# A change to a kernel

A Trainium2 kernel in raw Bass. Each change is traced through the code before it is run; then its result is given, and at the end why.

## The inputs

From the reference program:

~~~python
D_MODEL = 1024
BATCH = 1
SEQ = 256
DEPTH = 2
HEAD_DIM = 64
A_HEADS = 8
B_HEADS = 4
C_HEADS = 4
A_WIDTH = A_HEADS * HEAD_DIM
B_WIDTH = B_HEADS * HEAD_DIM
C_WIDTH = C_HEADS * HEAD_DIM
MIX_WIDTH = A_WIDTH + B_WIDTH + C_WIDTH
MOBA_BLOCK = 256
MOBA_TOPK = 3
MOBA_QCHUNK = 128
RET_CHUNK = 256
MLSTM_CHUNK = 128
PAD_MULT = 256
CONV_K = 4
RMS_EPS = 1e-6
HEAD_NORM_EPS = 1e-5
ROPE_BASE = 10000.0
SPLIT_SIZES = [A_WIDTH] * 4 + [B_WIDTH] * 4 + [C_WIDTH] * 5 + [C_HEADS, C_HEADS]
N_IN = sum(SPLIT_SIZES)
DEPTH_2 = 1
GRID_W = 64
D_MIX = D_MODEL
N_Q_HEADS = 8
N_KV_HEADS = 2
GQA_GROUP = N_Q_HEADS // N_KV_HEADS
ATTN_W = N_Q_HEADS * HEAD_DIM
KV_W = N_KV_HEADS * HEAD_DIM
LRU_W = D_MIX - ATTN_W
LRU_BLOCKS = 8
LRU_BW = LRU_W // LRU_BLOCKS
LRU_C = 8.0
CONV_W = 4
CONV_PAD_L = 2
ROPE_THETA = 10000.0
ROPE_HALF = HEAD_DIM // 2
Q_BLOCK = 128
N_EXPERTS = 32
TOP_K = 4
D_FF = D_MODEL
SWIGLU_ALPHA = 1.702
SWIGLU_LIMIT = 7.0
MOE_BLOCK = 256
NORM_EPS = 1e-5
def setup_inputs(seed=0):
    out = dict(first_inputs(seed))
    for name, value in second_inputs(seed + 1).items():
        if name != "x":
            out[name + "_2"] = value
    return out
def setup_inputs(seed=0):
    import zlib
    import numpy as np
    out = dict(_drawn_inputs(seed))
    spreads = {}
    factors = {'b_gate_2': 8.0, 'b_up_2': 24.172, 'b_down_2': 8.0}
    for name, (base, spread) in spreads.items():
        noise = np.random.default_rng([zlib.crc32(name.encode()), seed]).standard_normal(out[name].shape)
        drawn = base * np.exp(spread * noise) if base else spread * noise
        out[name] = __import__('jax').numpy.asarray(drawn.astype(out[name].dtype))
    for name, factor in factors.items():
        out[name] = (out[name] * factor).astype(out[name].dtype)
    return out
~~~

## The kernel

This version passes the check below. Parts that the changes do not touch are left out, as marked.

~~~python
from contextlib import ExitStack
import numpy as np
import concourse.bass as bass
from concourse import mybir
F32 = mybir.dt.float32
BF16 = mybir.dt.bfloat16
I32 = mybir.dt.int32
U32 = mybir.dt.uint32
ALU = mybir.AluOpType
ACT = mybir.ActivationFunctionType
AX = mybir.AxisListType.X
P = 128
D = 1024
S = 256
TC = S // P
KC = D // P
HD = 64
DEPTH = 2
# ... lines 19 to 24 left out
E = 32
TOPK = 4
T = 64
SLOTS = 6
SLOT = 4096
CAUSAL = 3 * P
# ... lines 31 to 33 left out
IN_GROUPS = [(4096, 264), (3072, 512), (0, 512), (512, 512), (3584, 512),
# ... lines 35 to 38 left out
EXPERT_LOADS = [("w_gate_2", 0), ("w_up_2", 0), ("w_gate_2", 1), ("w_up_2", 1), ("w_down_2", 0), ("w_down_2", 1)]
EXPERT_TURNS = len(EXPERT_LOADS)
TR_L, PJ_L, SC_L = 16, 18, 27
ARG_L, RES_L, POW_L = 8, 11, 3
OUT_L = 4
PJ_0, OUT_0 = 5, 2
# ... lines 45 to 52 left out
def shape_constants():
    f = np.float32
    p = np.arange(P)
    t = {}
    t["ident"] = np.eye(P, dtype=f)
    t["ones"] = np.ones((P, P), f)
    swap = (p // HD) * HD + (p % HD + HD // 2) % HD
    t["swap"] = np.eye(P, dtype=f)[:, swap]
    half = HD // 2
    theta = (1.0 / (f(10000.0) ** np.linspace(0.0, 1.0, half, dtype=f))).astype(f)
    ang = (np.arange(S, dtype=f)[None, :] * theta[p % half][:, None]).astype(f)
    sign = np.where(p % HD < half, -1.0, 1.0).astype(f)
    t["ret_cos"] = np.cos(ang).astype(f)
    t["ret_sin"] = (np.sin(ang) * sign[:, None]).astype(f)
    lg = np.log(1.0 - 2.0 ** (-5.0 - np.arange(B_HEADS, dtype=f))).astype(f)
    dec = []
    for h in range(B_HEADS):
        for m0, n0, n1 in ((0, 0, 256), (128, 128, 256)):
            diff = (np.arange(n0, n1)[None, :] - (m0 + p)[:, None]).astype(f)
            dec.append(np.where(diff >= 0, np.exp(lg[h] * np.maximum(diff, 0)), 0.0) * SCALE)
    t["decay"] = np.concatenate(dec, 1).astype(f)
    dist = [(q0 + p)[:, None] - np.arange(n)[None, :] for q0, n in ((0, 128), (128, 256))]
    dist = np.concatenate(dist, 1).astype(f)
    t["dist"] = np.where(dist >= 0, dist, 1e30).astype(f)
    t["tri"] = (p[:, None] <= p[None, :]).astype(f)
    t["before"] = (p[:, None] < p[None, :]).astype(f)
    inv = (f(10000.0) ** (-np.arange(16, dtype=f) / 16)).astype(f)
    for name, fn in (("rope_cos", np.cos), ("rope_sin", np.sin)):
# ... lines 81 to 87 left out
        t[name] = np.concatenate(cols, 1)
    t["iota64"] = np.tile(np.arange(T, dtype=f), (P, 2))
    t["iota32"] = np.tile(np.arange(E, dtype=f), (P, 1))
    t["row_head"] = np.concatenate([np.repeat((p == h).astype(f)[:, None], P, 1) for h in range(C_HEADS)], 1)
    at, pos = {}, 0
    for k, v in t.items():
        at[k] = (pos, v.shape[1])
        pos += v.shape[1]
    return np.concatenate([v.astype(f) for v in t.values()], 1), at
def build(nc, ins, out):
    consts_at = ins["consts_at"]
    ctx = ExitStack()
    with ctx:
        def sb(name, shape, dt=F32):
# ... lines 102 to 108 stand in the diff
            return const[:, a:a + n]
# ... lines 110 to 124 stand in the diff
        small = sb("small", [P, 256])
        wr = sb("wr", [P, KC, E])
        mem1 = sb("mem1", [P, 8 * S])
        mem2 = sb("mem2", [P, 4 * 260])
# ... lines 129 to 141 stand in the diff
        rotB = mem3[:, 0:4 * S].rearrange("p (c s) -> p c s", c=4)
        qkC = mem3[:, 4 * S:].rearrange("p (c s) -> p c s", c=4)
        wC = mem4[:, :].rearrange("p (h n) -> p h n", h=C_HEADS)
        sB = wC
        prob = mem5[:, 0:4 * CAUSAL].rearrange("p (h n) -> p h n", h=4)
        probT = mem5[:, 4 * CAUSAL:].rearrange("p (h n) -> p h n", h=2)
        rw = mem5[0:C_HEADS, :].rearrange("p (r n) -> p r n", r=9)
        xn_flat = xn[:, :, :].rearrange("p c d -> p (c d)")
        yBC = xn_flat[:, 0:512].rearrange("p (g d) -> p g d", d=HD)
        tmp = xn_flat[:, 512:1024].rearrange("p (g d) -> p g d", d=HD)
# ... lines 152 to 157 left out
        flat2 = lambda a: a[:, :, :].rearrange("p c n -> p (c n)")
        gate = [[four(mem1[:, 0:4 * S]), four(mem1[:, 4 * S:8 * S])], [four(flat2(vA)), four(flat2(vgB))]]
        decay2 = [agT, eg]
# ... lines 161 to 163 left out
        qk = mem4[:, 0:1280].rearrange("p (c h d) -> p c h d", c=TC, h=Q_HEADS + KV_HEADS)
# ... lines 165 to 169 left out
        ao = agT
# ... lines 171 to 173 left out
            return small[:, 136 + 8 * i:144 + 8 * i]
        top_at = sb("top_at", [P, TC, 8], U32)
        n_more, n_before = sb("n_more", [P, E], I32), sb("n_before", [P, E], I32)
        at = [0]
        def piece(*shape):
            n = int(np.prod(shape))
            a = mem2[:, at[0]:at[0] + n]
            at[0] += n
            return a if len(shape) == 1 else a.rearrange("p (c n) -> p c n", c=shape[0])
        logits, mask, expL, gates, half_gates = (piece(TC, E) for _ in range(5))
# ... lines 184 to 191 stand in the diff
        xTx, yx_sb = mem5[:, 0:512], mem5[:, 512:1024]
        gT, gTx = mem5[:, 1024:1280], mem5[:, 1280:1536]
        sel = mem5[:, 1536:1664].rearrange("p (c n) -> p c n", c=TC)
        selg = mem5[:, 1664:1920].rearrange("p (c n) -> p c n", c=TC)
        bsel = mem5[:, 1920:1984]
        bank = [ctx.enter_context(nc.psum_tensor(f"bank{i}", [P, 512], F32)) for i in range(8)]
        PJ, TR, SC = bank[0:4], bank[4:6], bank[6:8]
        LB = [bank[6], bank[7], bank[4], bank[5]]
        GB, UB, YB, XS, XTB, HTB, OB = bank[0], bank[1], bank[2], bank[3], bank[4], bank[5], bank[6:8]
        x_in, consts_in = sem("x_in"), sem("consts_in")
        ident_in = sem("ident_in")
        params_in, roww_in = sem("params_in"), sem("roww_in")
        w_in_slot = [sem(f"w_in_slot{i}") for i in range(SLOTS)]
        w_used = sem("w_used")
        load_begun = sem("load_begun")
        x_ready = sem("x_ready")
        xn_ready = sem("xn_ready")
        xw_ready = sem("xw_ready")
        tr_ready, tr_used = sem("tr_ready"), sem("tr_used")
        pj_ready, pj_used = sem("pj_ready"), sem("pj_used")
        sc_ready, sc_used = sem("sc_ready"), sem("sc_used")
        out_ready = sem("out_ready")
        act_arg, act_res = sem("act_arg"), sem("act_res")
        pow_arg, pow_res = sem("pow_arg"), sem("pow_res")
        probs_ready = sem("probs_ready")
        rows_ready = sem("rows_ready")
        qkC_ready, rotB_ready = sem("qkC_ready"), sem("rotB_ready")
        yC_ready, yB_ready, agT_done = sem("yC_ready"), sem("yB_ready"), sem("agT_done")
        fills = sem("fills")
        dve_step = sem("dve_step")
        ex_step = sem("ex_step")
        xc_ready, lru_w_in, lru_w_zero = sem("xc_ready"), sem("lru_w_in"), sem("lru_w_zero")
        qk_ready, lru_ready, y2_ready = sem("qk_ready"), sem("lru_ready"), sem("y2_ready")
        bias_zero, bias_in, bdown_in, wr_in = sem("bias_zero"), sem("bias_in"), sem("bdown_in"), sem("wr_in")
        mask_ready, gates_ready, count_ready = sem("mask_ready"), sem("gates_ready"), sem("count_ready")
        out_done = sem("out_done")
        ex = {n: sem("ex_" + n) for n in
              ("sel", "xs", "xs_out", "xt", "xt_out", "gu", "gc", "eg", "h", "ht", "ht_out", "y", "y_out",
               "selg", "gt", "gt_out", "o", "acc", "pe", "dve", "act", "bsel")}
# ... lines 231 to 242 left out
        def param(dst, src):
            param_loads.append((dst, src))
# ... lines 245 to 249 left out
        for name, key, pat in (("norm1_g_2", "norm1", "(c p) -> c p"), ("conv_w_2", "conv_w", "t (c p) -> (t c) p"),
                               ("conv_b_2", "conv_b", "(c p) -> c p"), ("lru_ba_2", "ba", "d (c p) -> (d c) p"),
                               ("lru_bi_2", "bi", "d (c p) -> (d c) p"), ("lru_lam_2", "lam", "d (c p) -> (d c) p"),
                               ("attn_out_g_2", "attn_g", "(c p) -> c p"), ("lru_out_g_2", "lru_g", "(c p) -> c p"),
                               ("norm2_g_2", "norm2", "(c p) -> c p")):
            src = ins[name][0].rearrange(pat, p=P)
            param(rows[COL2[key]:COL2[key] + src.shape[0], :], src)
        param(hw_all[:, :, 0, :], ins["ret_norm_w"].partition_broadcast(P))
        param(hw_all[:, :, 1, :], ins["mlstm_norm_w"].partition_broadcast(P))
        param(qkw[:, 0, :], ins["q_norm_g_2"][0].partition_broadcast(P))
        param(qkw[:, 1, :], ins["k_norm_g_2"][0].partition_broadcast(P))
# ... lines 261 to 266 stand in the diff
            sp.dma_start(x[:, :, :], ins["x"][0].rearrange("(c p) d -> p c d", p=P)).then_inc(x_in, 16)
            for dst, src in param_loads[0::2]:
                sp.dma_start(dst, src).then_inc(params_in, 16)
            sp.wait_ge(params_in, 16 * N_PARAM_LOADS)
            def load(slot, dst, src):
                sp.dma_start(dst, src).then_inc(w_in_slot[slot], 16)
            def load_cols(slot, w, c0, n):
                load(slot, ring[:, slot, 0:KC * n].rearrange("p (k n) -> p k n", n=n),
                     w[:, c0:c0 + n].rearrange("(k p) n -> p k n", p=P))
            def slot_free(turn, l):
                if turn >= SLOTS:
                    sp.wait_ge(pj_ready, l * PJ_L + (PJ_0 + 2 * (turn - SLOTS + 1)))
                elif turn in (3, 4):
                    sp.wait_ge(out_ready, l * OUT_L + (OUT_0 - 4 + turn))
                else:
                    sp.wait_ge(pj_ready, l * PJ_L + [1, 3, 5, 0, 0, 1][turn])
                sp.sem_inc(load_begun, 1)
            with sp.Fori(0, DEPTH) as l:
                w_in = ins["w_in"][bass.ds(l, 1)].rearrange("a k n -> (a k) n")
                w_out = ins["w_out"][bass.ds(l, 1)].rearrange("a k n -> (a k) n")
                for turn in range(LAYER_TURNS - 1):
                    slot_free(turn, l)
                    if turn < len(IN_GROUPS):
                        load_cols(turn % SLOTS, w_in, *IN_GROUPS[turn])
                    else:
                        load_cols(turn % SLOTS, w_out, 512 * (turn - len(IN_GROUPS)), 512)
            for turn in range(BLOCK2_TURNS):
                slot_free(turn, DEPTH)
                if turn < len(IN2_GROUPS):
# ... lines 296 to 317 stand in the diff
        @block.gpsimd
        def _(pool):
            def load(dst, src, s):
                pool.dma_start(dst, src).then_inc(s, 16)
            load(wr[:, :, :], ins["w_router_2"][0].rearrange("(k p) n -> p k n", p=P), wr_in)
            load(roww[:, :], ins["final_norm_w"].partition_broadcast(P), roww_in)
            pool.memset(vC[:, :, :, HD:HD + 1], 1.0).then_inc(fills, 1)
            minus_half = small[:, 224:256]
            pool.memset(minus_half, -0.5).then_inc(fills, 1)
            def power(n, count):
# ... lines 328 to 331 left out
            pool.wait_ge(w_in_slot[1], 16)
            load(const[:, 2 * P:], ins["consts"][:, 2 * P:], consts_in)
            with pool.Fori(1, DEPTH * POW_L) as i:
# ... lines 335 to 343 left out
            pool.wait_ge(x_ready, 2 * DEPTH + 4)
            load(roww[:, :], ins["norm2_g_2"][0].partition_broadcast(P), roww_in)
            power2(20)
            power2(4)
            pool.wait_ge(x_ready, 2 * DEPTH + 6)
            pool.memset(bias[:, :, :], 0.0).then_inc(bias_zero, 1)
            pool.wait_ge(bias_zero, 1)
            load(bias[0:E, 0, :], ins["b_gate_2"][0], bias_in)
            load(bias[0:E, 1, :], ins["b_up_2"][0], bias_in)
            load(bdown[:, :], ins["b_down_2"][0], bdown_in)
            power2(2)
            pool.wait_ge(xn_ready, DEPTH + 2)
            load(roww[:, :], ins["final_g_2"].partition_broadcast(P), roww_in)
            power2(2)
        @block.scalar
        def _(act):
            A = nc.scalar.activation
            for dst, src in param_loads[1::2]:
                act.dma_start(dst, src).then_inc(params_in, 16)
            act.dma_start(gb_all[:, :, :], ins["gate_bias"].rearrange("l (g h) -> h l g", g=2),
# ... lines 364 to 370 stand in the diff
                    i = A(unread[:, c, :], src[:, c, :], ACT.Square, accum_out=small[:, at + c:at + 1 + c])
                i.then_inc(act_res, 1)
            with act.Fori(0, DEPTH) as l:
                def unit(u):
                    act.wait_ge(pj_ready, l * PJ_L + (PJ_0 + u + 1))
                    return PJ[u % 4]
                def used(i):
                    i.then_inc(pj_used, 1)
                def arg(n):
                    act.wait_ge(act_arg, l * ARG_L + n)
# ... lines 381 to 390 left out
                squares(x_ready, 2 * l, x, xn)
# ... lines 392 to 402 left out
                for c in range(2):
                    b = unit(4 + c)
                    used(A(qkA[:, 2 * c:2 * c + 2, :], b[:, :].rearrange("p (c s) -> p c s", c=2), ACT.Copy, scale=SCALE))
                    if c == 0:
                        arg(3)
                        result(A(eg[:, :, :], qkC[:, :, :], ACT.Tanh, scale=0.5))
# ... lines 409 to 422 left out
                for c in range(TC):
                    b = unit(10 + c)
                    used(A(vA[:, c, :], b[:, :], ACT.Copy))
                softmax_exp(1)
                act.wait_ge(qkC_ready, l + 1)
                for c in range(2):
                    b = unit(12 + c)[:, :].rearrange("p (c s) -> p c s", c=2)
                    A(agT[:, 2 * c:2 * c + 2, :], b, ACT.Copy)
                    used(A(eg[:, 2 * c:2 * c + 2, :], b, ACT.Tanh, scale=0.5))
# ... lines 432 to 435 left out
                for c in range(TC):
                    b = unit(16 + c)
                    A(vgB[:, c, :], b[:, :], ACT.Copy)
                    used(A(eB[:, c, :], b[:, 256:512], ACT.Tanh, scale=0.5))
# ... lines 440 to 455 left out
            squares(x_ready, 2 * DEPTH, x, mem3[:, :].rearrange("p (c d) -> p c d", c=TC))
            squares(xw_ready, 0, xn, mem1[:, :].rearrange("p (c d) -> p c d", c=TC), 66)
# ... lines 458 to 500 left out
            for dst, src in ((sqL, gate[0][0]), (sqA, ao)):
                arg2()
                A(dst[:, :, :], src[:, :, :], ACT.Square).then_inc(act_res, 1)
            squares(x_ready, 2 * DEPTH + 4, x, xn)
# ... lines 505 to 508 left out
            act.sem_inc(ex["y_out"], 1)
            act.wait_ge(ex["xs"], 1)
            by_chunk = lambda a: a.rearrange("q (p c) -> q c p", c=4)
            as_chunks = lambda a: a.rearrange("q (c p) -> q c p", c=4)
            A(as_chunks(xs_sb), by_chunk(XS[:, :]), ACT.Copy).then_inc(ex["xs_out"], 1)
            act.wait_ge(count_ready, 2)
            with act.Fori(0, E) as e:
                first = act.value_load(n_before[0:1, bass.ds(e, 1)], min_val=0, max_val=16)
                more = act.value_load(n_more[0:1, bass.ds(e, 1)], min_val=0, max_val=3)
                with act.If(more > 0):
                    with act.Fori(0, more) as b:
                        j = first + b
                        pe_at = lambda n: act.wait_ge(ex["pe"], j * 7 + n)
                        dve_at = lambda n: act.wait_ge(ex["dve"], j * 7 + n)
                        pe_at(1)
                        A(as_chunks(xs_sb), by_chunk(XS[:, :]), ACT.Copy).then_inc(ex["act"], 1)
                        dve_at(3)
                        A(tanh_g, g_sb, ACT.Tanh, scale=SWIGLU_ALPHA / 2).then_inc(ex["act"], 1)
                        pe_at(4)
                        A(hT_sb, HTB[:, :], ACT.Copy).then_inc(ex["act"], 1)
                        pe_at(5)
                        A(yx_sb, YB[:, :], ACT.Copy).then_inc(ex["act"], 1)
                act.wait_ge(ex["gc"], e + 1)
                A(tanh_g, g_sb, ACT.Tanh, scale=SWIGLU_ALPHA / 2).then_inc(ex["eg"], 1)
                act.wait_ge(ex["xs"], e + 2)
                A(as_chunks(xs_sb), by_chunk(XS[:, :]), ACT.Copy).then_inc(ex["xs_out"], 1)
                act.wait_ge(ex["ht"], e + 1)
                A(hT_sb, HTB[:, :], ACT.Copy).then_inc(ex["ht_out"], 1)
# ... lines 537 to 543 stand in the diff
            tp = nc.tensor.transpose
            def arrived(slot, n):
                pe.wait_ge(w_in_slot[slot], n * 16)
            def slot_cols(slot, n):
                return ring[:, slot, 0:KC * n].rearrange("p (k n) -> p k n", n=n)
            def project_T(b, w, c, n=2):
                for j in range(n):
                    for k in range(KC):
                        i = mm(b[:, S * j:S * j + S], w[:, k, P * (c + j):P * (c + j + 1)], hT[:, k, :],
                               start=(k == 0), stop=(k == KC - 1))
                return i
            def project(b, w, c, n):
                for k in range(KC):
                    i = mm(b[:, 0:n], hT[:, k, P * c:P * (c + 1)], w[:, k, 0:n], start=(k == 0), stop=(k == KC - 1))
# ... lines 558 to 562 left out
            pe.sem_inc(pj_ready, PJ_0)
            pe.sem_inc(out_ready, OUT_0)
# ... lines 565 to 567 left out
            with pe.Fori(0, DEPTH) as l:
# ... lines 569 to 579 left out
                def group(g, kind):
                    slot, n = g % SLOTS, IN_GROUPS[g][1]
                    arrived(slot, l * in_loads[slot] + (g // SLOTS + 1))
                    w = slot_cols(slot, n)
# ... lines 584 to 587 left out
                def a_scores(pair):
# ... lines 589 to 591 left out
                    for j in range(2):
                        for b, r in zip(banks, (0, HD)):
# ... lines 594 to 604 left out
                def a_out(pair):
                    b = sc([14, 17, 24, 25][pair])
                    pe.wait_ge(tr_used, l * TR_L + [9, 11, 13, 16][pair])
                    for kc in range(2):
                        for j in range(2):
                            h = 2 * pair + j
                            src = probT[:, j, 0:S] if kc == 0 else probT[:, j, S:CAUSAL]
                            i = mm(b[HD * j:HD * (j + 1), P * kc:S], vA[:, kc, HD * h:HD * (h + 1)], src,
# ... lines 613 to 658 left out
                for c in range(TC):
                    b = sc(8 + c)
                    for h in range(C_HEADS):
                        o = b[:, (HD + 1) * h:(HD + 1) * (h + 1)]
                        lhs = [wC[:, h, 0:P]] if c == 0 else [wC[:, h, P:S], wC[:, h, S:CAUSAL]]
                        for s, w in enumerate(lhs):
                            i = mm(o, w, vC[:, s, h, :], start=(s == 0), stop=(s == len(lhs) - 1),
# ... lines 666 to 698 left out
                for c in range(TC):
                    for h in range(B_HEADS):
                        o = b[:, 256 * c + HD * h:256 * c + HD * (h + 1)]
                        lhs = [sB[:, h, 0:P]] if c == 0 else [sB[:, h, P:S], sB[:, h, S:CAUSAL]]
                        for s, w in enumerate(lhs):
                            i = mm(o, w, vgB[:, s, HD * h:HD * (h + 1)], start=(s == 0), stop=(s == len(lhs) - 1),
# ... lines 705 to 707 left out
                arrived(3, l * in_loads[3] + 2)
                arrived(4, l * in_loads[4] + 2)
                w = [slot_cols(3, 512), slot_cols(4, 512)]
                def out_rows(k, lhs, first=False):
                    for c in range(TC):
                        for h in range(2):
                            mm(PJ[2 * c + h][:, :], lhs[:, P * c:P * (c + 1)], w[h][:, k, :], start=first, stop=False)
                pe.wait_ge(tr_used, l * TR_L + 14)
                for k in (6, 7):
                    out_rows(k, yT[:, k - 4, :], first=(k == 6))
                pe.wait_ge(sc_used, l * SC_L + 26)
                for k in range(4):
                    out_rows(k, agT[:, k, :])
# ... lines 721 to 727 left out
                for c in range(TC):
                    for h in range(2):
# ... lines 730 to 732 left out
                        i.then_inc(out_ready, 1)
# ... lines 734 to 742 left out
            def turn_tokens(s, ready, src):
                pe.wait_ge(s, ready)
                for u in range(4):
                    b = tr2()
                    for k in (2 * u, 2 * u + 1):
                        for c in range(TC):
                            o = S * (k - 2 * u) + P * c
                            i = tp(b[:, o:o + P], src[:, c, P * k:P * (k + 1)], ident)
                    i.then_inc(tr_ready, 1)
                pe.wait_ge(tr_used, tr_n[0])
            def group2(g, kind, u):
                slot, n = g, IN2_GROUPS[g][1]
                arrived(slot, DEPTH * in_loads[slot] + 1)
                w = slot_cols(slot, n)
# ... lines 757 to 810 left out
            def attn_rows(ks, first):
                pe.wait_ge(y2_ready, 1 if first else 2)
                for n, k in enumerate(ks):
                    for c in range(TC):
                        for h in range(2):
                            i = mm(PJ[2 * c + h][:, :], yT[:, k, P * c:P * (c + 1)], w[h][:, k, :],
                                   start=(first and n == 0), stop=(not first and n == 1))
# ... lines 818 to 827 left out
            arrived(4, DEPTH * in_loads[4] + 1)
            arrived(5, DEPTH * in_loads[5] + 1)
# ... lines 830 to 834 left out
            attn_rows((1, 3), False).then_inc(out_ready, 1)
# ... lines 836 to 844 left out
            for n, (c, h) in enumerate(((0, 0), (0, 1), (1, 0), (1, 1))):
# ... lines 846 to 849 left out
                i.then_inc(out_ready, 1)
            turn_tokens(x_ready, 2 * DEPTH + 6, x)
            pe.wait_ge(wr_in, 16)
            for c in range(TC):
                for k in range(KC):
                    i = mm(PJ[0][:, E * c:E * (c + 1)], hT[:, k, P * c:P * (c + 1)], wr[:, k, :],
                           start=(k == 0), stop=(k == KC - 1), skip_group_check=True)
            i.then_inc(out_ready, 1)
            pe.wait_ge(mask_ready, 1)
            before = K("before")
            mm(PJ[1][:, 0:E], before, mask[:, 0, :], start=True, stop=True)
            mm(PJ[1][:, E:2 * E], ones, mask[:, 0, :], start=True, stop=False, skip_group_check=True)
            mm(PJ[1][:, E:2 * E], before, mask[:, 1, :], start=False, stop=True, skip_group_check=True)
            mm(PJ[1][:, 2 * E:3 * E], ones, mask[:, 0, :], start=True, stop=False, skip_group_check=True)
            mm(PJ[1][:, 2 * E:3 * E], ones, mask[:, 1, :], start=False, stop=True, skip_group_check=True).then_inc(out_ready, 1)
            pe.wait_ge(gates_ready, 1)
            b = tr2()
            for c in range(TC):
                i = tp(b[0:E, P * c:P * (c + 1)], gates[:, c, :], ident)
# ... lines 869 to 871 left out
            for c in range(TC):
                for h in range(2):
                    if (c, h) == (0, 1):
                        pe.wait_ge(gates_ready, 2)
                    i = mm(PJ[2 * c + h][:, :], gatesT[:, P * c:P * (c + 1)], bdown[:, 512 * h:512 * (h + 1)],
                           start=True, stop=True)
            i.then_inc(out_ready, 1)
            def halves(f):
                for n in range(2):
                    i = f(n, slice(T * n, T * (n + 1)))
                return i
            def gather(sel):
                for c in range(TC):
                    i = halves(lambda n, at: mm(XS[at, :], sel[:, c, :], xn[:, c, 512 * n:512 * (n + 1)],
                                                start=(c == 0), stop=(c == TC - 1), skip_group_check=True))
                return i
            def turn4(dst, src):
# ... lines 889 to 896 stand in the diff
                                                skip_group_check=True))
                return i
            def biases():
                for m, dst in enumerate((GB, UB)):
                    i = halves(lambda n, at: mm(dst[at, :], bsel[:, :], bias[:, m, 512 * n:512 * (n + 1)],
                                                start=False, stop=True, skip_group_check=True))
                return i
            def add_up(c, gT, y):
                return halves(lambda n, at: mm(OB[n][:, :], gT[at, P * c:P * (c + 1)], y[at, :], start=True, stop=True))
            def turn_gates(i=None):
                for c in range(TC):
# ... lines 908 to 978 stand in the diff
            pe.wait_ge(ex["acc"], 2 * E + 1)
            add_up(1, gT, y_sb).then_inc(ex["o"], 1)
        @block.vector
        def _(v):
            tt, ts, stt = v.tensor_tensor, v.tensor_scalar, v.scalar_tensor_tensor
            def bc(a, n):
                return a.unsqueeze(2).to_broadcast([a.shape[0], a.shape[1], n])
            v.memset(small[:, 0:32], 1.0).then_inc(dve_step, 1)
            v.wait_ge(dve_step, 1)
            v.wait_ge(tr_ready, 1)
# ... lines 989 to 991 left out
            v.sem_inc(x_ready, 2)
            with v.Fori(0, DEPTH) as l:
# ... lines 994 to 1024 left out
                st.go(v.tensor_copy(cols[:, 0:N_ROWS1], cols_all[:, bass.ds(l * N_ROWS1, N_ROWS1)]))
                st.go(v.tensor_copy(gb[:, :], gb_all[:, bass.ds(l, 1), :].rearrange("p a b -> p (a b)")))
                st.go(v.tensor_copy(hw[:, :, :], hw_all[:, bass.ds(l, 1), :, :].rearrange("p a b c -> p (a b) c")))
                st.go(v.memset(rawC[:, :, 0:3], 0.0))
                result(1)
                ts(small[:, 0:2], small[:, 64:66], 1.0 / D, RMS_EPS, ALU.mult, ALU.add).then_inc(pow_arg, 1)
# ... lines 1031 to 1034 left out
                for u in range(4):
                    b = tr(u)
                    st.go(ts(hT[:, 2 * u, :], b[:, 0:S], cols[:, 2 * u:2 * u + 1], None, ALU.mult))
                    tr_done(ts(hT[:, 2 * u + 1, :], b[:, S:512], cols[:, 2 * u + 1:2 * u + 2], None, ALU.mult))
# ... lines 1039 to 1077 left out
                gated(qkC[:, :, :], eg[:, :, :], qkC[:, :, :]).then_inc(qkC_ready, 1)
# ... lines 1079 to 1132 left out
                def a_gate(pair):
                    b = sc([14, 17, 24, 25][pair])
                    sc_done(stt(out=agT[:, pair, :], in0=b[:, 0:S], scalar=0.5, in1=agT[:, pair, :], op0=ALU.mult,
# ... lines 1136 to 1154 left out
                head_norm(hw[:, 1, :], cg[:, :, 0:256], 2, yC_ready)
# ... lines 1156 to 1159 left out
                st.do(gated(agT[:, :, :], eg[:, :, :], agT[:, :, :]))
# ... lines 1161 to 1192 left out
                st.go(gated(vgB[:, :, 256:512], eB[:, :, :], vgB[:, :, 256:512]))
# ... lines 1194 to 1196 left out
                head_norm(hw[:, 0, :], vgB[:, :, 256:512], 3, yB_ready)
                b = tr(15)
                tr_done(v.tensor_copy(yT[:, 0:2, :], b[:, :].rearrange("p (c s) -> p c s", c=2)))
                for c in range(TC):
                    for h in range(2):
                        v.wait_ge(out_ready, l * OUT_L + (OUT_0 + 2 * c + h + 1))
                        i = tt(x[:, c, 512 * h:512 * (h + 1)], x[:, c, 512 * h:512 * (h + 1)], PJ[2 * c + h][:, :], ALU.add)
                        if h:
                            i.then_inc(x_ready, 1)
                        else:
                            st.go(i)
                v.wait_ge(x_ready, 2 * l + 4)
# ... lines 1209 to 1227 left out
            def rstd(eps):
                powered(ts(small[:, 0:2], small[:, 64:66], 1.0 / D, eps, ALU.mult, ALU.add))
            def turned_tokens(scale):
                for u in range(4):
                    b = tr2()
                    if scale is None:
                        tr2_done(v.tensor_copy(hT[:, 2 * u:2 * u + 2, :], b[:, :].rearrange("p (c s) -> p c s", c=2)))
                    else:
                        st.go(ts(hT[:, 2 * u, :], b[:, 0:S], scale(2 * u), None, ALU.mult))
                        tr2_done(ts(hT[:, 2 * u + 1, :], b[:, S:512], scale(2 * u + 1), None, ALU.mult))
# ... lines 1238 to 1247 left out
            st.do(ts(small[:, 0:2], small[:, 64:66], 1.0 / D, RMS_EPS, ALU.mult, ALU.add))
# ... lines 1249 to 1256 left out
            for c in range(TC):
                i = stt(out=x[:, c, :], in0=x[:, c, :], scalar=small[:, 32 + c:33 + c], in1=roww[:, :], op0=ALU.mult,
                        op1=ALU.mult)
                i.then_inc(x_ready, 1)
# ... lines 1261 to 1400 left out
            v.sem_inc(tr_used, 1)
# ... lines 1402 to 1405 left out
            v.sem_inc(tr_used, 1)
            v.wait_ge(out_ready, OUT_0 + OUT_L * DEPTH + 1)
            for banks, at, last in ((PJ, 32, False), (LB, 34, True)):
                for n in range(4):
                    c, h = n // 2, n % 2
                    if last:
                        v.wait_ge(out_ready, OUT_0 + OUT_L * DEPTH + 2 + n)
# ... lines 1413 to 1415 left out
                    i.then_inc(x_ready, 1) if last and h else st.go(i)
                st.wait()
            v.wait_ge(x_ready, 2 * DEPTH + 6)
# ... lines 1419 to 1422 left out
            v.wait_ge(out_ready, OUT_0 + OUT_L * DEPTH + 6)
# ... lines 1424 to 1435 left out
            for k in range(TOPK):
                for c in range(TC):
                    at = top_atf[:, c, k:k + 1]
# ... lines 1439 to 1455 left out
            tt(gates, gates, bc(rsum, E), ALU.mult).then_inc(gates_ready, 1)
            v.wait_ge(gates_ready, 1)
            st.go(ts(half_gates, gates, 0.5, None, ALU.mult))
            v.wait_ge(out_ready, OUT_0 + OUT_L * DEPTH + 7)
# ... lines 1460 to 1467 left out
            v.tensor_copy(n_more[:, :], nblk).then_inc(count_ready, 1)
            tt(n_before[:, :], ncum, nblk, ALU.subtract).then_inc(count_ready, 1)
            v.sem_inc(gates_ready, 1)
            b = tr2()
            tr2_done(v.tensor_copy(gatesT, b[0:E, 0:S]))
            v.wait_ge(out_ready, OUT_0 + OUT_L * DEPTH + 8)
# ... lines 1474 to 1477 left out
            def select(at0, at1, ready):
                st2.go(ts(sel[:, 0, :], iota[:, 0:T], at0, None, ALU.is_equal))
                ts(sel[:, 1, :], iota[:, 0:T], at1, None, ALU.is_equal).then_inc(ready, 1)
# ... lines 1481 to 1500 left out
            v.sem_inc(ex["gt_out"], 1)
            v.tensor_copy(bsel[:, :], ident[:, 0:1].to_broadcast([P, T])).then_inc(ex["bsel"], 1)
            select(place[:, 0, 0:1], place[:, 1, 0:1], ex["sel"])
            v.wait_ge(ex["xt"], 1)
            v.tensor_copy(xT, XTB[:, :]).then_inc(ex["xt_out"], 1)
            st_main = st.base + st.n
            with v.Fori(0, E) as e:
                first = v.value_load(n_before[0:1, bass.ds(e, 1)], min_val=0, max_val=16)
                more = v.value_load(n_more[0:1, bass.ds(e, 1)], min_val=0, max_val=3)
# ... lines 1510 to 1512 left out
                with v.If(more > 0):
                    with v.Fori(0, more) as b:
                        j = first + b
                        st2 = Steps(v, ex_step, j * EX_STEPS + (e * PRE_STEPS + PRE_STEPS))
                        done = ex["dve"]
                        pe_at = lambda n: v.wait_ge(ex["pe"], j * 7 + n)
                        act_at = lambda n: v.wait_ge(ex["act"], j * 4 + n)
# ... lines 1520 to 1525 left out
                        v.tensor_copy(xTx, XTB[:, :]).then_inc(done, 1)
                        pe_at(3)
                        hidden(done, lambda i: i.then_inc(done, 1), lambda: (act_at(2), st2.wait()))
                        pe_at(4)
                        v.tensor_copy(gTx, XS[:, 0:S]).then_inc(done, 1)
# ... lines 1531 to 1535 left out
                v.wait_ge(ex_step, (first + more) * EX_STEPS + (e * PRE_STEPS + PRE_STEPS))
                st2 = Steps(v, dve_step, e * MAIN_STEPS + st_main)
                v.wait_ge(ex["xs"], e + 1)
                select(place[:, 0, bass.ds(e + 1, 1)], place[:, 1, bass.ds(e + 1, 1)], ex["sel"])
                for c, i in enumerate(select_gates([place[:, 0, bass.ds(e, 1)], place[:, 1, bass.ds(e, 1)]], e)):
                    i.then_inc(ex["selg"], 1) if c else st2.go(i)
                v.wait_ge(ex["gu"], e + 1)
                hidden(ex["h"], lambda i: i.then_inc(ex["gc"], 1), lambda: (v.wait_ge(ex["eg"], e + 1), st2.wait()))
                v.tensor_copy(bsel[:, :], ident[:, bass.ds(e + 1, 1)].to_broadcast([P, T])).then_inc(ex["bsel"], 1)
                v.wait_ge(ex["xt"], e + 2)
                v.tensor_copy(xT, XTB[:, :]).then_inc(ex["xt_out"], 1)
# ... lines 1547 to 1550 left out
                v.wait_ge(ex["gt"], e + 1)
                v.tensor_copy(gT, XS[:, 0:S]).then_inc(ex["gt_out"], 1)
# ... lines 1553 to 1555 left out
            v.wait_ge(ex["o"], 2 * E + 1)
            add_sums(0, ex["acc"])
            v.wait_ge(ex["o"], 2 * E + 2)
            add_sums(1, ex["acc"])
            v.wait_ge(ex["acc"], 2 * E + 2)
            v.sem_inc(x_ready, 2)
# ... lines 1562 to 1564 left out
            for c in range(TC):
                i = stt(out=xn[:, c, :], in0=x[:, c, :], scalar=small[:, 32 + c:33 + c], in1=roww[:, :], op0=ALU.mult,
                        op1=ALU.mult)
                i.then_inc(x_ready, 1)
# ... lines 1569 to 1587 left out
~~~

## The check

Each version is built for the chip and then run in the instruction-level simulator with its race detector on. The run must end, and the outputs must be finite and agree with the reference within bounds. A version can fail by a data race, a semaphore race, a deadlock, NaN or inf, wrong values, a read of memory that it has not written, or a refusal by the build. The simulator fills memory that was never written with NaN and refuses most reads of bytes that still belong to an earlier tile.

## Change 1, to the kernel above

~~~diff
--- before.py
+++ after.py
@@ -102,7 +102,12 @@
             return ctx.enter_context(nc.sbuf_tensor(name, shape, dt))
         def sem(name):
             return ctx.enter_context(nc.semaphore(name))
-        ring = sb("ring", [P, SLOTS, SLOT])
+        ring = sb("ring", [P, SLOTS + 2, SLOT])
+        def before(slot, at, shape):
+            n = int(np.prod(shape))
+            a = ring[:, SLOTS + slot, at:at + n]
+            dims = "abc"[:len(shape)]
+            return a.rearrange(f"p ({' '.join(dims)}) -> p {' '.join(dims)}", **dict(zip(dims, shape)))
         const = sb("const", [P, ins["consts"].shape[1]])
         def K(name):
             a, n = consts_at[name]
@@ -110,15 +115,15 @@
         ident, ones = K("ident"), K("ones")
         x = sb("x", [P, TC, D])
         xn = sb("xn", [P, TC, D])
-        hT = sb("hT", [P, KC, S])
+        hT = before(1, 0, (KC, S))
         yT = hT
         rows = sb("rows", [P, P])
         cols_all = sb("cols_all", [P, P])
         cols = sb("cols", [P, 32])
         gb_all = sb("gb_all", [C_HEADS, DEPTH, 2])
         gb = sb("gb", [C_HEADS, 2])
-        hw_all = sb("hw_all", [P, DEPTH, 2, 256])
-        hw = sb("hw", [P, 2, 256])
+        hw_all = before(1, 3072, (DEPTH, 2, 256))
+        hw = before(0, 3584, (2, 256))
         roww = sb("roww", [P, D])
         qkw = sb("qkw", [P, 2, HD])
         brout = sb("brout", [P, E])
@@ -129,13 +134,13 @@
         mem3 = sb("mem3", [P, 8 * S])
         mem4 = sb("mem4", [P, C_HEADS * CAUSAL])
         mem5 = sb("mem5", [P, 6 * CAUSAL])
-        vA = sb("vA", [P, TC, 512])
+        vA = before(1, 2048, (TC, 512))
         vC = sb("vC", [P, TC, C_HEADS, HD + 1])
         cg = sb("cg", [P, TC, 264])
-        vgB = sb("vgB", [P, TC, 512])
-        agT = sb("agT", [P, 4, S])
-        eg = sb("eg", [P, 4, S])
-        eB = sb("eB", [P, TC, 256])
+        vgB = before(0, 2048, (TC, 512))
+        agT = before(0, 0, (4, S))
+        eg = before(0, 1024, (4, S))
+        eB = before(0, 3072, (TC, 256))
         qkA = mem1[:, :].rearrange("p (c s) -> p c s", c=8)
         rawC = mem2[:, :].rearrange("p (c s) -> p c s", c=4)
         rawB = mem2[:, 0:4 * S].rearrange("p (c s) -> p c s", c=4)
@@ -184,8 +189,8 @@
         top, top_atf, place = piece(TC, 8), piece(TC, 8), piece(TC, E + 1)
         negL, rsum, rest = piece(TC), piece(TC), piece(TC)
         nblk, ncum = piece(E), piece(E)
-        gatesT = mem4[0:E, 0:S]
-        bdown = flat2(vA)[0:E, :]
+        gatesT = mem4[0:E, D:D + S]
+        bdown = mem4[0:E, 0:D]
         bias = const[:, free_at:free_at + 2 * D].rearrange("p (m n) -> p m n", m=2)
         xs_sb, xT, g_sb, tanh_g = (mem1[:, 512 * i:512 * (i + 1)] for i in range(4))
         u_sb, h_sb, hT_sb, y_sb = (mem3[:, 512 * i:512 * (i + 1)] for i in range(4))
@@ -261,6 +266,7 @@
         param(brout[:, :], ins["b_router_2"][0].partition_broadcast(P))
         block = ctx.enter_context(nc.Block())
         in_loads = [len([t for t in range(LAYER_TURNS - 1) if t % SLOTS == s]) for s in range(SLOTS)]
+        slot_base = [DEPTH * n + 1 for n in in_loads]
         @block.sync
         def _(sp):
             sp.dma_start(const[:, 0:2 * P], ins["consts"][:, 0:2 * P]).then_inc(ident_in, 16)
@@ -296,22 +302,37 @@
                     load_cols(turn, ins["w_in_2"][0], *IN2_GROUPS[turn])
                 else:
                     load_cols(turn, ins["w_out_2"][0], 512 * (turn - len(IN2_GROUPS)), 512)
-            def load_expert(e, free):
+            def load_expert(e, free, odd):
                 for turn, (name, h) in enumerate(EXPERT_LOADS):
                     free(turn)
                     src = ins[name][0, e, 512 * h:512 * h + 512, :]
-                    load(turn, ring[:, turn, :], src.rearrange("a (p c) n -> p (a c n)", p=P))
+                    slot = turn + (SLOTS if odd and turn < 2 else 0)
+                    load(turn, ring[:, slot, :], src.rearrange("a (p c) n -> p (a c n)", p=P))
             def free_of_block2(turn):
                 if turn < 4:
                     sp.wait_ge(pj_ready, PJ_0 + DEPTH * PJ_L + [2, 4, 14, 16][turn])
                 else:
                     sp.wait_ge(out_ready, OUT_0 + OUT_L * DEPTH + turn)
-            load_expert(slice(0, 1), free_of_block2)
-            with sp.Fori(0, E - 1) as e:
-                def free_of_expert(turn):
-                    sp.wait_ge(w_used, e * EXPERT_TURNS + (turn + 1))
-                    sp.sem_inc(load_begun, 1)
-                load_expert(bass.ds(e + 1, 1), free_of_expert)
+            def free_of_layers(turn):
+                if turn == 0:
+                    sp.wait_ge(x_ready, 2 * DEPTH + 6)
+                elif turn == 1:
+                    sp.wait_ge(out_ready, OUT_0 + OUT_L * DEPTH + 6)
+                else:
+                    sp.wait_ge(w_used, turn + 1)
+            def expert_free(e, turn):
+                if turn < 2:
+                    sp.wait_ge(w_in_slot[turn], (e + slot_base[turn]) * 16)
+                    sp.wait_ge(w_used, (e - 2) * EXPERT_TURNS + (turn + 1))
+                else:
+                    sp.wait_ge(w_used, (e - 1) * EXPERT_TURNS + (turn + 1))
+                sp.sem_inc(load_begun, 1)
+            load_expert(slice(0, 1), free_of_block2, 0)
+            load_expert(slice(1, 2), free_of_layers, 1)
+            with sp.Fori(0, E // 2 - 1) as pair:
+                for odd in range(2):
+                    e = pair * 2 + (2 + odd)
+                    load_expert(bass.ds(e, 1), lambda turn: expert_free(e, turn), odd)
             sp.wait_ge(x_ready, 2 * DEPTH + 10)
             sp.dma_start(out[0].rearrange("(c p) d -> p c d", p=P), xn[:, :, :]).then_inc(out_done, 16)
             sp.wait_ge(out_done, 16)
@@ -364,7 +385,6 @@
                           allow_slow_non_contiguous=True).then_inc(params_in, 16)
             act.wait_ge(x_in, 16)
             act.wait_ge(fills, 2)
-            hT_rows = hT[:, :, :].rearrange("p (c k) s -> p c (k s)", c=TC)
             def squares(s, ready, src, unread, at=64):
                 for c in range(TC):
                     act.wait_ge(s, ready + (c + 1))
@@ -537,7 +557,7 @@
                 act.wait_ge(w_used, e * EXPERT_TURNS + EXPERT_TURNS)
                 act.wait_ge(ex["o"], e * 2 + 2)
                 A(y_sb, YB[:, :], ACT.Copy).then_inc(ex["y_out"], 1)
-            squares(x_ready, 2 * DEPTH + 6, x, hT_rows)
+            squares(x_ready, 2 * DEPTH + 6, x, ring[:, 0, 0:2 * D].rearrange("p (c d) -> p c d", c=TC))
         @block.tensor
         def _(pe):
             mm = nc.tensor.matmul
@@ -889,8 +909,8 @@
                 for c in range(4):
                     i = tp(dst[:, P * c:P * (c + 1)], src[:, P * c:P * (c + 1)], ident)
                 return i
-            def product(dst, slot, lhs, h, done):
-                w = ring[:, slot, :].rearrange("p (c n) -> p c n", c=4)
+            def product(dst, slot, lhs, h, done, odd):
+                w = ring[:, slot + (SLOTS if odd and slot < 2 else 0), :].rearrange("p (c n) -> p c n", c=4)
                 for c in range(4):
                     i = halves(lambda n, at: mm(dst[at, :], lhs[:, c, T * h:T * (h + 1)], w[:, c, 512 * n:512 * (n + 1)],
                                                 start=(h == 0 and c == 0), stop=(done and h == 1 and c == 3),
@@ -908,71 +928,72 @@
                     i = tp(XS[:, P * c:P * (c + 1)], selg[:, c, :], ident)
                 return i
             chunked = lambda a: a.rearrange("p (c q) -> p c q", c=4)
-            slot_base = [(DEPTH * in_loads[s] + 1) for s in range(SLOTS)]
             pe.wait_ge(ex["sel"], 1)
             gather(sel).then_inc(ex["xs"], 1)
             pe.wait_ge(ex["xs_out"], 1)
             turn4(XTB, xs_sb).then_inc(ex["xt"], 1)
             pe.wait_ge(count_ready, 2)
             pe.wait_ge(bias_in, 32)
-            with pe.Fori(0, E) as e:
-                first = pe.value_load(n_before[0:1, bass.ds(e, 1)], min_val=0, max_val=16)
-                more = pe.value_load(n_more[0:1, bass.ds(e, 1)], min_val=0, max_val=3)
-                def weights(turn):
-                    arrived(turn, e + (slot_base[turn] + 1))
-                with pe.If(more > 0):
-                    with pe.Fori(0, more) as b:
-                        j = first + b
-                        up = lambda i: i.then_inc(ex["pe"], 1)
-                        act_at = lambda n: pe.wait_ge(ex["act"], j * 4 + n)
-                        dve_at = lambda n: pe.wait_ge(ex["dve"], j * 7 + n)
-                        dve_at(1)
-                        up(gather(sel))
-                        act_at(1)
-                        up(turn4(XTB, xs_sb))
-                        dve_at(2)
-                        pe.wait_ge(ex["bsel"], e + 1)
-                        for turn in range(4):
-                            weights(turn)
-                            product((GB, UB)[turn % 2], turn, chunked(xTx), turn // 2, False)
-                        up(biases())
-                        dve_at(4)
-                        turn_gates()
-                        up(turn4(HTB, h_sb))
-                        act_at(3)
-                        pe.wait_ge(ex["y_out"], e + 1)
-                        for h in range(2):
-                            weights(4 + h)
-                            i = product(YB, 4 + h, chunked(hT_sb), h, True)
-                        up(i)
-                        act_at(4)
-                        dve_at(5)
-                        up(add_up(0, gTx, yx_sb))
-                        dve_at(6)
-                        up(add_up(1, gTx, yx_sb))
-                pe.wait_ge(ex["xt_out"], e + 1)
-                pe.wait_ge(ex["bsel"], e + 1)
-                for turn in range(4):
-                    weights(turn)
-                    product((GB, UB)[turn % 2], turn, chunked(xT), turn // 2, False).then_inc(w_used, 1)
-                biases().then_inc(ex["gu"], 1)
-                pe.wait_ge(ex["sel"], e + 2)
-                gather(sel).then_inc(ex["xs"], 1)
-                pe.wait_ge(ex["y_out"], e + 1)
-                pe.wait_ge(ex["gt_out"], e + 1)
-                add_up(0, gT, y_sb).then_inc(ex["o"], 1)
-                pe.wait_ge(ex["xs_out"], e + 2)
-                turn4(XTB, xs_sb).then_inc(ex["xt"], 1)
-                pe.wait_ge(ex["h"], e + 1)
-                turn4(HTB, h_sb).then_inc(ex["ht"], 1)
-                pe.wait_ge(ex["ht_out"], e + 1)
-                for h in range(2):
-                    weights(4 + h)
-                    product(YB, 4 + h, chunked(hT_sb), h, True).then_inc(w_used, 1)
-                pe.wait_ge(ex["acc"], e * 2 + 1)
-                add_up(1, gT, y_sb).then_inc(ex["o"], 1)
-                pe.wait_ge(ex["selg"], e + 1)
-                turn_gates().then_inc(ex["gt"], 1)
+            with pe.Fori(0, E // 2) as pair:
+                for odd in range(2):
+                    e = pair * 2 + odd
+                    first = pe.value_load(n_before[0:1, bass.ds(e, 1)], min_val=0, max_val=16)
+                    more = pe.value_load(n_more[0:1, bass.ds(e, 1)], min_val=0, max_val=3)
+                    def weights(turn):
+                        arrived(turn, e + (slot_base[turn] + 1))
+                    with pe.If(more > 0):
+                        with pe.Fori(0, more) as b:
+                            j = first + b
+                            up = lambda i: i.then_inc(ex["pe"], 1)
+                            act_at = lambda n: pe.wait_ge(ex["act"], j * 4 + n)
+                            dve_at = lambda n: pe.wait_ge(ex["dve"], j * 7 + n)
+                            dve_at(1)
+                            up(gather(sel))
+                            act_at(1)
+                            up(turn4(XTB, xs_sb))
+                            dve_at(2)
+                            pe.wait_ge(ex["bsel"], e + 1)
+                            for turn in range(4):
+                                weights(turn)
+                                product((GB, UB)[turn % 2], turn, chunked(xTx), turn // 2, False, odd)
+                            up(biases())
+                            dve_at(4)
+                            turn_gates()
+                            up(turn4(HTB, h_sb))
+                            act_at(3)
+                            pe.wait_ge(ex["y_out"], e + 1)
+                            for h in range(2):
+                                weights(4 + h)
+                                i = product(YB, 4 + h, chunked(hT_sb), h, True, odd)
+                            up(i)
+                            act_at(4)
+                            dve_at(5)
+                            up(add_up(0, gTx, yx_sb))
+                            dve_at(6)
+                            up(add_up(1, gTx, yx_sb))
+                    pe.wait_ge(ex["xt_out"], e + 1)
+                    pe.wait_ge(ex["bsel"], e + 1)
+                    for turn in range(4):
+                        weights(turn)
+                        product((GB, UB)[turn % 2], turn, chunked(xT), turn // 2, False, odd).then_inc(w_used, 1)
+                    biases().then_inc(ex["gu"], 1)
+                    pe.wait_ge(ex["sel"], e + 2)
+                    gather(sel).then_inc(ex["xs"], 1)
+                    pe.wait_ge(ex["y_out"], e + 1)
+                    pe.wait_ge(ex["gt_out"], e + 1)
+                    add_up(0, gT, y_sb).then_inc(ex["o"], 1)
+                    pe.wait_ge(ex["xs_out"], e + 2)
+                    turn4(XTB, xs_sb).then_inc(ex["xt"], 1)
+                    pe.wait_ge(ex["h"], e + 1)
+                    turn4(HTB, h_sb).then_inc(ex["ht"], 1)
+                    pe.wait_ge(ex["ht_out"], e + 1)
+                    for h in range(2):
+                        weights(4 + h)
+                        product(YB, 4 + h, chunked(hT_sb), h, True, odd).then_inc(w_used, 1)
+                    pe.wait_ge(ex["acc"], e * 2 + 1)
+                    add_up(1, gT, y_sb).then_inc(ex["o"], 1)
+                    pe.wait_ge(ex["selg"], e + 1)
+                    turn_gates().then_inc(ex["gt"], 1)
             pe.wait_ge(ex["y_out"], E + 1)
             pe.wait_ge(ex["gt_out"], E + 1)
             add_up(0, gT, y_sb).then_inc(ex["o"], 1)
~~~

### Trace

1. The diff, in order.
- `ring` grows from 6 to 8 slots of 4096 fp32. `before` makes views into slots 6 and 7.
- `hT`, `hw_all`, `hw`, `vA`, `vgB`, `agT`, `eg`, `eB` become such views.
- `gatesT` and `bdown` move to `mem4[0:E, 1024:1280]` and `mem4[0:E, 0:1024]`.
- `slot_base` is hoisted so that SP can use it.
- SP: expert 1 gets its own load with `free_of_layers`; experts 2 to 31 run in 15 pairs with `expert_free`. Odd experts put turns 0 and 1 in slots 6 and 7. Semaphores: `w_in_slot`, `w_used`, `load_begun`, `x_ready`, `out_ready`.
- ACT: `hT_rows` goes; the last `squares` writes into ring slot 0.
- PE: `product` takes `odd`; the expert loop becomes 16 trips of two experts.

2. Space and shape. Slot 6: `agT` 0:1024, `eg` 1024:2048, `vgB` 2048:3072, `eB` 3072:3584, `hw` 3584:4096. Slot 7: `hT` 0:2048, `vA` 2048:3072, `hw_all` 3072:4096 (2·2·256). Nothing overlaps and both end at 4096. Removed per partition: 8+4+2+4+4+4+4+2 = 32 KiB; added: 2·16 = 32 KiB. The total is unchanged.

3. Does the name `before` clash with `before = K("before")`? That assignment is local to the PE function, whose printed uses are the matrix, and every call `before(slot, ...)` is in `build`. The views are access patterns sliced the way `mem1` views already are. Legal.

4. `mem4` holds 4·384 = 1536 columns, so 1280 fits. The pool loads `bdown` after `pool.wait_ge(x_ready, 2 * DEPTH + 6)`, when the attention that reads `qk` (`mem4[:, 0:1280]`) has been added into `x`. `gatesT` shares no columns with `bdown`. Users of `mem4` on left-out lines cannot be checked.

5. Does slot 6 get overwritten while a layer or block 2 view is live? Expert 1 turn 0 waits `x_ready >= 2*DEPTH + 6`, which the vector engine posts with the second half of the last `x` update. The block 2 uses of `agT`, `eg`, `vgB` (`decay2`, `gate`, `ao`) feed that update. The printed lines show no later use.

6. Slot 7: turn 1 waits `out_ready >= OUT_0 + OUT_L*DEPTH + 6`, the router matmul's increment, following +1 for the first rows and +2 to +5 for the four banks. That matmul is the last printed reader of `hT`, and `bdown` has left `vA`. The former late writer, `hT_rows`, now writes slot 0. Ordered.

7. Final `squares` into slot 0: its first wait is `x_ready >= 2*DEPTH + 7`, posted by `v.sem_inc(x_ready, 2)` after `ex["acc"]` reaches 2E+2. Expert 30 was the last in slot 0, and PE has long read it. No DMA to slot 0 remains. This place is safe.

8. `w_used` by hand. PE posts six per expert, turns 0 to 5. Expert 2, turn 0: `w_used >= 1`, expert 0's turn 0, the last user of slot 0. Expert 3, turn 0: `>= 7`, expert 1 in slot 6. Expert 2, turn 2: `>= 9`, expert 1 in slot 2. Expert 31, turn 5: `>= 186`, expert 30's last. Expert 1, turn 2: `>= 3`. The extra-block reads precede the main ones on the in-order PE. Memory reuse closes, and no cycle appears: each load waits on earlier work only.

9. Now the arrival counts. `load(turn, ring[:, slot, :], ...)` posts to `w_in_slot[turn]` whichever slot is used. So slots 0 and 6 share `w_in_slot[0]`, and slots 1 and 7 share `w_in_slot[1]`. PE waits `arrived(turn, e + (slot_base[turn] + 1))`. With B = `slot_base[0]` loads before the experts, expert 0 needs 16(B+1), expert 1 needs 16(B+2).

10. Can two loads on one of these semaphores be in flight? For experts 2 to 31, `sp.wait_ge(w_in_slot[turn], (e + slot_base[turn]) * 16)` stands before the issue. Expert 2 waits for 16(B+2), which means both earlier loads have fully landed; expert 31 waits for 16(B+31). That part is ordered.

11. Expert 1 does not take that path. `free_of_layers` for turn 0 contains only `sp.wait_ge(x_ready, 2 * DEPTH + 6)`, for turn 1 only the `out_ready` wait. Does either imply that expert 0's load has landed? Expert 0's turn 0 is issued after `pj_ready >= PJ_0 + DEPTH*PJ_L + 2`. The first printed wait for its data is PE's `weights(0)` in the expert loop, after `pe.wait_ge(count_ready, 2)`. `count_ready` comes after the router, so after both `x_ready` +6 and `out_ready` +6. Neither wait carries the arrival.

12. Could queue order close it? Both DMAs are issued by SP, but the Trainium skill's DMA page says completion is not FIFO per issuing engine. It also says that two DMAs in flight on one semaphore let a wait for the first pass on the second's early increments, and asks for one semaphore per in-flight slot.

13. With numbers: after block 2, `w_in_slot[0]` is 16B. Expert 0's load into slot 0 and expert 1's into slot 6 add 16 each. PE's wait for 16(B+1) can be met by, say, 10 of the first and 6 of the second, with slot 0 still partly unwritten. The same holds for slots 1 and 7 on `w_in_slot[1]`. Turns 2 to 5 of expert 1 escape, because `w_used >= turn + 1` follows PE's own `arrived` on expert 0.

14. Remaining: `load_begun` gets no increment for expert 1, and no printed line waits on it. The PE body is otherwise the old one with `e = pair * 2 + odd`, covering 0 to 31.

15. Weighing. Memory reuse, space and counts hold up. The unclosed place is expert 1's turns 0 and 1, issued with nothing showing expert 0's load on the same semaphore complete, so PE's wait can be met by different increments. In a timed run the first load probably landed much earlier, so values would likely be right; an ordering-based detector would still see the missing edge. A data race on slot 0 is the consequence, but the ambiguous wait is met at the semaphore first. A semaphore race is the forecast.

Verdict before the run: it fails with a semaphore race (chance of passing: 24 in 100).

### Result

The version failed with a semaphore race.

~~~text
SemaphoreRace: PE (I-1934) waits for semaphore $105 w_in_slot0 >= 96, which can be met by SP (I-192) (incremented it to 96) and also by SP (I-204) (incremented it to 112): on hardware the wait may pass after either.
~~~

## Why change 1 failed

Another version passed the same check. Against the failing version:

~~~diff
--- before.py
+++ after.py
@@ -206,7 +206,7 @@
         x_in, consts_in = sem("x_in"), sem("consts_in")
         ident_in = sem("ident_in")
         params_in, roww_in = sem("params_in"), sem("roww_in")
-        w_in_slot = [sem(f"w_in_slot{i}") for i in range(SLOTS)]
+        w_in_slot = [sem(f"w_in_slot{i}") for i in range(SLOTS + 2)]
         w_used = sem("w_used")
         load_begun = sem("load_begun")
         x_ready = sem("x_ready")
@@ -307,7 +307,7 @@
                     free(turn)
                     src = ins[name][0, e, 512 * h:512 * h + 512, :]
                     slot = turn + (SLOTS if odd and turn < 2 else 0)
-                    load(turn, ring[:, slot, :], src.rearrange("a (p c) n -> p (a c n)", p=P))
+                    load(slot, ring[:, slot, :], src.rearrange("a (p c) n -> p (a c n)", p=P))
             def free_of_block2(turn):
                 if turn < 4:
                     sp.wait_ge(pj_ready, PJ_0 + DEPTH * PJ_L + [2, 4, 14, 16][turn])
@@ -322,7 +322,6 @@
                     sp.wait_ge(w_used, turn + 1)
             def expert_free(e, turn):
                 if turn < 2:
-                    sp.wait_ge(w_in_slot[turn], (e + slot_base[turn]) * 16)
                     sp.wait_ge(w_used, (e - 2) * EXPERT_TURNS + (turn + 1))
                 else:
                     sp.wait_ge(w_used, (e - 1) * EXPERT_TURNS + (turn + 1))
@@ -940,7 +939,12 @@
                     first = pe.value_load(n_before[0:1, bass.ds(e, 1)], min_val=0, max_val=16)
                     more = pe.value_load(n_more[0:1, bass.ds(e, 1)], min_val=0, max_val=3)
                     def weights(turn):
-                        arrived(turn, e + (slot_base[turn] + 1))
+                        if turn >= 2:
+                            arrived(turn, e + (slot_base[turn] + 1))
+                        elif odd:
+                            arrived(SLOTS + turn, pair + 1)
+                        else:
+                            arrived(turn, pair + (slot_base[turn] + 1))
                     with pe.If(more > 0):
                         with pe.Fori(0, more) as b:
                             j = first + b
~~~

`load(turn, ring[:, slot, :], ...)` posts to `w_in_slot[turn]` even when `slot` is `turn + SLOTS`. Expert 0's gate load into slot 0 and expert 1's into slot 6 therefore share one semaphore. Before the experts it stands at 80, since the message's 96 is 16·(`slot_base[0]` + 1), so `slot_base[0]` is 5. Expert 0's load raises it to 96 and expert 1's to 112, the values that the message gives for I-192 and I-204.

Expert 1's turn 0 waits only for `x_ready`, so nothing shows the first load landed before the second is issued. PE's wait for 96 can be met by a mixture of both. `w_in_slot[1]` has the same shape; no message names it.

In the passing kernel every later load followed `w_used`, which PE raises only after `arrived`. The repair's two extra semaphores, `load(slot, ...)` and the split counts in `weights` restore that: slot 0's next load, expert 2's, follows `w_used >= 1`. The dropped `w_in_slot` wait fitted only the shared count. This is a cure.

The deciding rule stands in both the message and the Trainium skill's DMA page: loads in flight on one semaphore let a wait for the first of them pass early. The page reports stale data measured on trn2, so on a chip PE could read stale weights here; how often was not measured.

The trace in hindsight. Steps 9 to 13 decided it: the shared `w_in_slot[turn]`, the missing arrival wait in `free_of_layers`, and the DMA page against queue order. Step 13's 16(B+1) is 16·6 = 96 and expert 1's load ends at 16·7 = 112, as in the message. Step 8's counts recompute to 1, 7, 9, 186 and 3.

The result settles whether the block 2 waits order the two loads: they do not. The passing version keeps the printed slot 6 and 7 views and the `mem4` moves of steps 4 to 7, which supports those closings in the simulator; steps 4 and 5 rested partly on left-out lines. The data race that step 15 names as a consequence is not reported, and the separate semaphores remove its cause.

To carry over. When a change adds buffer slots so that a load is issued earlier, and the waits count each load by itself rather than the total, check that each slot has its own arrival semaphore, or that every second load on a shared one, the first special-cased one included, waits until the earlier load has fully arrived.
